# A change to a kernel

A Trainium2 kernel in Tile. Each change is traced through the code before it is run; then its result is given, and at the end why.

## The inputs

From the reference program:

~~~python
D_MODEL = 2048
BATCH = 1
SEQ = 256
DEPTH = 1
CHUNK = 64
MEM_LEN = 256
D_MIX = D_MODEL
D_POOL = D_MIX // 2
POOL_WINDOWS = (2, 4, 8, 16)
N_POOL_GROUPS = len(POOL_WINDOWS)
POOL_GROUP = D_POOL // N_POOL_GROUPS
D_GLA = D_MIX - D_POOL
GLA_HEADS = 4
GLA_DV = D_GLA // GLA_HEADS
GLA_DK = GLA_DV // 2
D_GLA_K = GLA_HEADS * GLA_DK
GLA_GATE_RANK = 16
GLA_GATE_TEMP = 16.0
XATTN_HEADS = 4
XATTN_HEAD_DIM = D_MODEL // XATTN_HEADS
D_FF = ((8 * D_MODEL // 3 + 255) // 256) * 256
RMS_EPS = 1e-6
IN_SPLITS = (D_POOL,
             D_POOL + D_GLA_K,
             D_POOL + 2 * D_GLA_K,
             D_POOL + 2 * D_GLA_K + D_GLA,
             D_POOL + 2 * D_GLA_K + 2 * D_GLA)
IN_COLS = D_POOL + 2 * D_GLA_K + 2 * D_GLA + GLA_GATE_RANK
kernel_name = "hymba_pool_gla_macaron_memxattn"
_drawn_inputs = setup_inputs
def setup_inputs(seed: int = 0) -> dict:
    key = jax.random.key(seed)
    ks = jax.random.split(key, 32)
    def dense(k, shape, fan_in):
        return jax.random.normal(k, shape, jnp.float32) * (fan_in ** -0.5)
    def gain(k, shape):
        return 1.0 + 0.02 * jax.random.normal(k, shape, jnp.float32)
    L = DEPTH
    return {
        "x": jax.random.normal(ks[0], (BATCH, SEQ, D_MODEL), jnp.float32),
        "mem": jax.random.normal(ks[1], (BATCH, MEM_LEN, D_MODEL), jnp.float32),
        "ffn1_norm": gain(ks[2], (L, D_MODEL)),
        "ffn1_w_gate": dense(ks[3], (L, D_MODEL, D_FF), D_MODEL),
        "ffn1_w_up": dense(ks[4], (L, D_MODEL, D_FF), D_MODEL),
        "ffn1_w_down": dense(ks[5], (L, D_FF, D_MODEL), D_FF),
        "mix_norm": gain(ks[6], (L, D_MODEL)),
        "w_in": dense(ks[7], (L, D_MODEL, IN_COLS), D_MODEL),
        "pool_w": dense(ks[8], (L, N_POOL_GROUPS, POOL_GROUP, POOL_GROUP), POOL_GROUP),
        "pool_scale": 1.0 + 0.1 * jax.random.normal(ks[9], (L, D_POOL), jnp.float32),
        "gla_w_a2": dense(ks[10], (L, GLA_GATE_RANK, D_GLA_K), GLA_GATE_RANK),
        "gla_b_a": 0.1 * jax.random.normal(ks[11], (L, D_GLA_K), jnp.float32),
        "gla_head_norm": gain(ks[12], (L, D_GLA)),
        "w_out": dense(ks[13], (L, D_MIX, D_MODEL), D_MIX),
        "xattn_norm": gain(ks[14], (L, D_MODEL)),
        "mem_norm": gain(ks[15], (L, D_MODEL)),
        "xattn_w_q": dense(ks[16], (L, D_MODEL, D_MODEL), D_MODEL),
        "xattn_w_kv": dense(ks[17], (L, D_MODEL, 2 * D_MODEL), D_MODEL),
        "xattn_w_o": dense(ks[18], (L, D_MODEL, D_MODEL), D_MODEL),
        "ffn2_norm": gain(ks[19], (L, D_MODEL)),
        "ffn2_w_gate": dense(ks[20], (L, D_MODEL, D_FF), D_MODEL),
        "ffn2_w_up": dense(ks[21], (L, D_MODEL, D_FF), D_MODEL),
        "ffn2_w_down": dense(ks[22], (L, D_FF, D_MODEL), D_FF),
        "final_norm": gain(ks[23], (D_MODEL,)),
    }
def setup_inputs(seed=0):
    import zlib
    import numpy as np
    out = dict(_drawn_inputs(seed))
    spreads = {}
    factors = {'ffn1_norm': 5.649,
     'mix_norm': 3.272,
     'gla_b_a': 3.692,
     'gla_head_norm': 8.0,
     'xattn_norm': 8.0,
     'mem_norm': 8.0,
     'ffn2_norm': 21.445,
     'final_norm': 8.263}
    for name, (base, spread) in spreads.items():
        noise = np.random.default_rng([zlib.crc32(name.encode()), seed]).standard_normal(out[name].shape)
        drawn = base * np.exp(spread * noise) if base else spread * noise
        out[name] = __import__('jax').numpy.asarray(drawn.astype(out[name].dtype))
    for name, factor in factors.items():
        out[name] = (out[name] * factor).astype(out[name].dtype)
    return out
~~~

## The kernel

This version passes the check below. Parts that the changes do not touch are left out, as marked.

~~~python
from contextlib import ExitStack
import concourse.bass as bass
import concourse.tile as tile
from concourse import mybir
from concourse.masks import make_identity
F32 = mybir.dt.float32
F32R = mybir.dt.float32r
AF = mybir.ActivationFunctionType
ALU = mybir.AluOpType
AX = mybir.AxisListType
PSUM = bass.MemoryType.PSUM
P = 128
D = 2048
S = 256
M = 256
FF = 5632
KT = D // P
NB = 512
CH = 64
H = 4
DK = 128
DV = 256
EPS = 1e-6
XHD = D // H
WINDOWS = (2, 4, 8, 16)
PAD = 16
G_FFN1, G_MIX, G_X, G_MEM, G_FFN2, G_PS, G_HN, G_BA, G_END = 0, 16, 32, 48, 64, 80, 88, 96, 100
class Stream:
    AHEAD = 2
    RAW = 3
    FIRST = 4
    def __init__(self):
        self.items = []
        self.units = []
        self.pending = []
    def _flush(self):
        due = [f for n, f in self.pending if n <= 0]
        self.pending = [(n, f) for n, f in self.pending if n > 0]
        self.items += [(None, f) for f in due]
    def op(self, f, after=0):
        self.pending.append((after, f))
        self._flush()
    def unit(self, load, f, split=None, prepare=None):
        self.items.append((len(self.units), f))
        self.units.append((load, split, prepare))
        self.pending = [(n - 1, h) for n, h in self.pending]
        self._flush()
    def emit(self, load, prepare, split):
        done, w, late = -1, {}, []
        for u, f in self.items:
            if u is None:
                f()
                continue
            ahead = 1 if u < self.FIRST else self.AHEAD
            while done < min(u + ahead, len(self.units) - 1):
                done += 1
                while late:
                    late.pop(0)()
                if done + 1 < len(self.units):
                    prepare(done + 1, self.units[done + 1][2])
                w[done], rest = split(done, self.units[done][1])
                def finish(done=done, rest=rest):
                    if rest:
                        rest()
                    if done + self.RAW < len(self.units):
                        load(done + self.RAW)
                if rest:
                    late.append(finish)
                else:
                    finish()
            f(*w.pop(u))
def build(ctx, tc, I, out):
    nc = tc.nc
    st = Stream()
    head = ctx.enter_context(tc.tile_pool(name="head", bufs=1))
    main = ctx.enter_context(tc.tile_pool(name="main", bufs=1))
    wpool = ctx.enter_context(tc.tile_pool(name="wpool", bufs=1))
    const = ctx.enter_context(tc.tile_pool(name="const", bufs=1))
    tmp = ctx.enter_context(tc.tile_pool(name="tmp", bufs=1))
    psum = ctx.enter_context(tc.tile_pool(name="psum", bufs=4, space=PSUM))
    scope = {"stack": None}
    def open_scope(name):
        def f():
            scope["stack"] = ExitStack()
            scope["pool"] = scope["stack"].enter_context(
                tc.tile_pool(name=name, bufs=1, reuse_waits="tile")
            )
        return f
    def close_scope():
        scope["stack"].close()
        scope["stack"] = None
    def ptile(name):
        return psum.tile([P, 2, NB], F32, tag="ps", name=name)
    def four(ps):
        return ps.rearrange("p a (b c) -> p (a b) c", c=S)
    cnt = [0]
    def uid(s):
        cnt[0] += 1
        return f"{s}{cnt[0]}"
    def ctile():
        return scope["pool"].tile([P, 2, S], F32, tag="c", name=uid("c"), bufs=2)
    def ttile():
        return scope["pool"].tile([P, 2, S], F32, tag="t", name=uid("t"), bufs=3)
    LINE = 32
    def whole_lines(pool, shape, dt, tag, name, bufs=1):
        n = 1
        for s in shape[1:]:
            n *= s
        t = pool.tile([shape[0], -(-n // LINE) * LINE], dt, tag=tag, name=name, bufs=bufs)[:, :n]
        if len(shape) == 3:
            t = t.rearrange("p (a b) -> p a b", b=shape[2])
        elif len(shape) == 4:
            t = t.rearrange("p (a b c) -> p a b c", b=shape[2], c=shape[3])
        return t
    def ctl(name, shape):
        return whole_lines(const, shape, F32, name, name)
    ident = head.tile([P, P], F32, tag="ident", name="ident")
    make_identity(nc, ident)
    ones = const.tile([P, P], F32, tag="ones", name="ones")
    nc.vector.memset(ones, 1.0)
    invc = ctl("invc", [P, PAD])
    for t in range(PAD):
        nc.gpsimd.memset(invc[:, t : t + 1], 1.0 / (t + 1))
    gains = ctl("gains", [P, G_END])
    Rcol = ctl("Rcol", [P, 2])
    Rm = ctl("Rm", [P, 2])
    ss = ctl("ss", [P, 2, 8])
    sums = ctl("sums", [P, 2])
    chain = ctl("chain", [P, 2, 8])
    dram = ctx.enter_context(tc.tile_pool(name="dram", bufs=1, space=bass.MemoryType.DRAM))
    X = [dram.tile([S, 2 * NB], F32, tag=f"X{b}", name=f"X{b}") for b in range(2)]
    xs = main.tile([P, KT, 2, S], F32R, tag="xs", name="xs")
    ys = main.tile([P, KT, 2, S], F32R, tag="ys", name="ys")
    def gcol(i):
        return gains[:, i : i + 1]
    def bc(r, n=2):
        return r.unsqueeze(1).to_broadcast([P, n, r.shape[1]])
    def f32(ap):
        return ap.bitcast(F32)
    def rsqrt(dst, sums, n, w):
        v, r = chain[:, 0, :w], chain[:, 1, :w]
        nc.vector.tensor_scalar(
            out=v, in0=sums, scalar1=0.25 / n, scalar2=0.25 * EPS, op0=ALU.mult, op1=ALU.add
        )
        nc.scalar.activation(r, v, AF.Sqrt)
        nc.vector.reciprocal(out=dst, in_=r)
        if w == 1:
            nc.vector.tensor_scalar(
                out=v, in0=v, scalar1=dst, scalar2=r, op0=ALU.mult, op1=ALU.add
            )
        else:
            nc.vector.tensor_tensor(out=v, in0=v, in1=dst, op=ALU.mult)
            nc.vector.tensor_tensor(out=v, in0=v, in1=r, op=ALU.add)
        nc.vector.reciprocal(out=dst, in_=v)
    def diagonal(col):
        d = scope["pool"].tile([P, P], F32, tag="diag", name=uid("diag"), bufs=4)
        nc.vector.tensor_scalar_mul(d, ident, col)
        return d
    def spread(ps, t, d):
        nc.tensor.matmul(ps[:, t * P : (t + 1) * P], ones, d, start=True, stop=True)
    def split_scaled(dst, kt, src, scale):
        hi = nc.scalar.activation(dst[:, kt, 0, :], src, AF.Copy, scale=scale)
        nc.vector.scalar_tensor_tensor(
            out=dst[:, kt, 1, :], in0=src, scalar=scale, in1=f32(dst[:, kt, 0, :]),
            op0=ALU.mult, op1=ALU.subtract,
        )
        return hi
    def split(hi, lo, src):
        nc.scalar.copy(hi, src)
        nc.vector.tensor_tensor(out=lo, in0=src, in1=f32(hi), op=ALU.subtract)
    def split_pair(dst, kt, src):
        split(dst[:, kt : kt + 2, 0, :], dst[:, kt : kt + 2, 1, :], src)
    def row_squares(src, c):
        for h in range(2):
            j = tmp.tile([P, S], F32, tag="j", name=uid("j"), bufs=2)
            nc.scalar.activation(j, src[h], AF.Square, accum_out=ss[:, h, c : c + 1])
    diag, rows = {}, {}
    def finish_norm(n, spread_too=True):
        nc.vector.tensor_reduce(out=sums, in_=ss[:, :, :n], axis=AX.X, op=ALU.add)
        rsqrt(Rcol, sums, D, 2)
        if spread_too:
            diag["R"] = [diagonal(Rcol[:, t : t + 1]) for t in range(2)]
    def spread_norm():
        ps = ptile(uid("ps"))
        for t in range(2):
            spread(ps[:, 0, :], t, diag["R"][t])
        R = rows["R"] = scope["pool"].tile([P, S], F32, tag="R", name=uid("R"))
        nc.vector.tensor_copy(R, ps[:, 0, :S])
    def joined(ps, dst, scale=None):
        c = ctile()
        nc.scalar.copy(c, ps[:, :, S:])
        nc.vector.tensor_tensor(out=dst, in0=ps[:, :, :S], in1=c, op=ALU.add)
        if scale is not None:
            nc.vector.tensor_tensor(out=dst, in0=dst, in1=bc(scale), op=ALU.mult)
    def block_a(srcs, act, evict, delays=(0, 1)):
        n_k = 4 * len(srcs)
        held = {}
        def unit(gi):
            def fn(wh, wl):
                if gi == 0:
                    held["ps"] = [ptile(uid("pa")) for _ in range(2)]
                wh, wl = (w.rearrange("p (k n) -> p k n", n=NB) for w in (wh, wl))
                for kk in range(4):
                    k = 4 * gi + kk
                    last = k == n_k - 1
                    a = act[:, k]
                    for n in range(4):
                        ps = held["ps"][n // 2][:, n % 2, :]
                        cols = slice(n * P, (n + 1) * P)
                        parts = [(ps, wh[:, kk, cols], a.rearrange("p a b -> p (a b)")),
                                 (ps[:, S:], wl[:, kk, cols], a[:, 0, :])]
                        if last:
                            parts.reverse()
                        for i, (o, w, x) in enumerate(parts):
                            nc.tensor.matmul(
                                o, w, x, start=k == 0 and i == 0, stop=last and i == 1
                            )
            return fn
        for gi, src in enumerate(srcs):
            st.unit(src, unit(gi))
        for p in range(2):
            st.op(lambda p=p: evict(p, held["ps"][p]), delays[p])
    def products(ps, act, k, h, wh, wl, first, last):
        tok = slice(h * P, (h + 1) * P)
        parts = [(act[:, k, 0, tok], wh), (act[:, k, 0, tok], wl), (act[:, k, 1, tok], wh)]
        for i, (a, w) in enumerate(parts):
            nc.tensor.matmul(ps, a, w, start=first and i == 0, stop=last and i == 2)
    def block_t(srcs, act, evict, delays=(0, 0)):
        n_k = 2 * len(srcs)
        held = {}
        def unit(gi):
            def fn(wh, wl):
                if gi == 0:
                    held["ps"] = [ptile(uid("pt")) for _ in range(2)]
                wh, wl = (w.rearrange("p (k j n) -> p k j n", j=2, n=NB) for w in (wh, wl))
                for j in range(2):
                    for kk in range(2):
                        k = 2 * gi + kk
                        for h in range(2):
                            products(held["ps"][j][:, h, :], act, k, h, wh[:, kk, j], wl[:, kk, j],
                                     k == 0, k == n_k - 1)
            return fn
# ... lines 243 to 246 left out
    def part_sums(act, ext, i, g):
        t = scope["pool"].tile([P, 4 * NB], F32, tag="T", name=uid("T"))
# ... lines 249 to 262 left out
    def add_weights(u, raw):
        t = scope["pool"].tile([P, 4 * NB], F32, tag="T", name=f"T{u}")
        w = raw.rearrange("p (b n) -> p b n", n=NB)
        v = t.rearrange("p (b n) -> p b n", n=NB)
        nc.vector.tensor_tensor(
            out=v[:, 0:2], in0=w[:, 1:3], in1=w[:, 0:1].to_broadcast([P, 2, NB]), op=ALU.add
        )
        nc.vector.tensor_tensor(out=v[:, 2], in0=v[:, 0], in1=w[:, 2], op=ALU.add)
        nc.vector.tensor_tensor(out=v[:, 3], in0=v[:, 2], in1=w[:, 3], op=ALU.add)
        return t
    def split_seven(u, raw, t):
        th, tl = (
            wpool.tile([P, 4 * NB], F32R, tag=n, name=f"{n}{u}", bufs=st.AHEAD + 1)
# ... lines 276 to 279 left out
        if True:
            r = [
                scope["pool"].tile([P, 3 * NB], F32R, tag=n, name=f"{n}{u}", bufs=2)
# ... lines 283 to 287 left out
    def seven(banks, act, ext, i, g, first, later, weights):
# ... lines 289 to 300 left out
        for n in order:
            (a, b), wh, wl = table[n]
            for j, (x, w) in enumerate(((a, wh), (a, wl), (b, wh))):
                nc.tensor.matmul(
                    banks[n], x, w, start=first and j == 0,
                    stop=not later and n in ("P1", "P5", "P6", "P7") and j == 2,
                )
    def block_s(srcs, act, ext, pairs, evict, delays=(0, 0)):
        held, n = {}, len(srcs)
        def open_banks():
            a, b, c, d = (ptile(uid("pt")) for _ in range(4))
            held["ps"] = (d, c)
            held["parts"] = (a, b)
            held["banks"] = {
                "P1": a[:, 0], "P6": a[:, 1], "P7": b[:, 0], "P5": b[:, 1],
                "P2": c[:, 0], "P4": c[:, 1], "P3": d[:, 0],
            }
        def unit_s(g):
            def fn(weights):
                if g == pairs[0]:
                    open_banks()
                seven(held["banks"], act, ext, pairs.index(g), g, g == pairs[0], g != pairs[-1],
                      weights)
            return fn
        def unit_p(g):
            def fn(wh, wl):
                wh, wl = (w.rearrange("p (k j n) -> p k j n", j=2, n=NB) for w in (wh, wl))
                for j in (1, 0):
                    for h in range(2):
                        for kk in range(2):
                            fresh = (j, h) == (0, 1) and g == min(set(range(n)) - set(pairs)) and kk == 0
                            products(held["ps"][j][:, h, :], act, 2 * g + kk, h, wh[:, kk, j],
                                     wl[:, kk, j], fresh, g == n - 1 and kk == 1)
            return fn
        def combine():
            e = held["e"] = scope["pool"].tile([P, 4, NB], F32, tag="sg", name=uid("sg"), bufs=2)
            a, b = held["parts"]
            nc.scalar.copy(e[:, 0], a[:, 0])
            nc.vector.tensor_tensor(out=e[:, 3], in0=a[:, 1], in1=e[:, 0], op=ALU.add)
            nc.vector.tensor_tensor(
                out=e[:, 1:3], in0=b, in1=e[:, 3:4].to_broadcast([P, 2, NB]), op=ALU.add
            )
            nc.vector.tensor_tensor(out=e[:, 3], in0=b[:, 1], in1=e[:, 1], op=ALU.add)
        def join(j):
            e = held["e"][:, 0:2] if j else held["e"][:, 2:4]
            nc.vector.tensor_tensor(
                out=e, in0=held["ps"][j], in1=e, op=ALU.add if j else ALU.subtract
            )
            evict(j, e)
# ... lines 350 to 360 left out
        held = {}
        def unit(gi):
            def fn(wh, wl):
                if gi == 0:
                    held["ps"] = ptile(uid("pb"))
                wh, wl = (w.rearrange("p (k n) -> p k n", n=NB) for w in (wh, wl))
                for kk in range(4):
                    k = 4 * gi + kk
                    for h in range(2):
                        products(held["ps"][:, h, :], act, k, h, wh[:, kk], wl[:, kk],
                                 k == 0, k == n_k - 1)
            return fn
# ... lines 373 to 375 left out
    def wload(dst, w, k0, n, n0, cols=NB):
        nc.sync.dma_start(
            dst, w[k0 * P : (k0 + n) * P, n0 : n0 + cols].rearrange("(k p) n -> p k n", p=P)
        )
    def wblock(w, n0, k0=0, nk=KT):
        def src(k):
            return lambda raw: wload(raw.rearrange("p (k n) -> p k n", n=NB), w, k, 4, n0)
        return [src(k0 + k) for k in range(0, nk, 4)]
# ... lines 384 to 386 left out
            def load(raw):
                raw = raw.rearrange("p (k n) -> p k n", n=2 * NB)
                if len(loaded) < 3:
                    for kk in range(2):
                        parts = (0, NB) if not loaded else (0,)
                        for c in parts:
                            n = 2 * NB // len(parts)
                            wload(raw[:, kk : kk + 1, c : c + n], w, k + kk, 1, n0 + c, n)
                            next(first_loads, None)
                else:
                    wload(raw, w, k, 2, n0, 2 * NB)
                loaded.append(1)
            return load
        return [src(k0 + k) for k in range(0, nk, 2)]
    def wtwo(wa, wb, n0, k0=0, nk=KT):
        def src(k):
            def load(raw):
                raw = raw.rearrange("p (k j n) -> p k j n", j=2, n=NB)
                for j, w in enumerate((wa, wb)):
                    wload(raw[:, :, j, :], w, k, 2, n0)
            return load
        return [src(k0 + k) for k in range(0, nk, 2)]
    def gain_columns(names, queue):
        t = rows["gain"] = scope["pool"].tile([P, P], F32, tag="gain", name=uid("gain"), bufs=2)
        nc.vector.memset(t, 0.0)
        for name, at, n in names:
            queue.dma_start(t[at : at + n, :], I[name].rearrange("o (k p) -> (o k) p", p=P))
    def turn_gains(lo, hi):
        ps = ptile(uid("pgain"))
        nc.tensor.transpose(ps[:, 0, :P], rows["gain"], ident)
        nc.vector.tensor_copy(gains[:, lo:hi], ps[:, 0, lo:hi])
    xrows = {}
    def x_tile(b):
        xrows[b] = scope["pool"].tile([P, 2, 2 * NB], F32, tag="sg", name=uid("x"), bufs=2)
        return xrows[b]
    def load_x(c):
        b = c // 4
        if c % 4 == 0:
            x_tile(b)
        at = (c % 4) * S
        nc.sync.dma_start(
            xrows[b][:, :, at : at + S],
            I["x"][0].rearrange("(h p) d -> p h d", p=P)[:, :, c * S : (c + 1) * S],
        )
    def first_load_order():
        for c in range(1, 8):
            load_x(c)
            yield
    first_loads = first_load_order()
    def x_cols(c, n):
        b = c // (2 * NB)
        return xrows[b][:, :, c - b * 2 * NB : c - b * 2 * NB + n]
    def x_chunk(c):
        v = ptile(uid("px"))[:, 0, :].rearrange("p (a b) -> p a b", a=2)
        k = 2 * c
        for j in range(2):
            for h in range(2):
                nc.tensor.transpose(
                    v[:, j, h * P : (h + 1) * P], x_cols((k + j) * P, P)[:, h], ident
                )
        for j in range(2):
            rows["hi", c] = split_scaled(xs, k + j, v[:, j, :], gcol(G_FFN1 + k + j))
    def x_squares(c):
        with tc.issue_after(rows["hi", c].ins):
            row_squares([x_cols(c * S, S)[:, h] for h in range(2)], c)
    def more_gains():
        gain_columns(
            [("mix_norm", G_MIX, 16), ("xattn_norm", G_X, 16), ("mem_norm", G_MEM, 16),
             ("ffn2_norm", G_FFN2, 16), ("pool_scale", G_PS, 8), ("gla_head_norm", G_HN, 8),
             ("gla_b_a", G_BA, 4)], nc.sync,
        )
    def fetch_x(b, src=None):
        t = x_tile(b)
        for h in range(2):
            rows_h = slice(h * P, (h + 1) * P)
            nc.sync.dma_start(
                t[:, h], X[b][rows_h, :] if src is None else src[rows_h, b * 2 * NB : (b + 1) * 2 * NB]
            )
    def store_x(b):
        for h in range(2):
            nc.sync.dma_start(X[b][h * P : (h + 1) * P, :], xrows[b][:, h])
    def residual(scale, b):
        def evict(j, ps):
            x = x_cols((2 * b + j) * NB, NB)
            nc.vector.scalar_tensor_tensor(
                out=x, in0=ps, scalar=scale, in1=x, op0=ALU.mult, op1=ALU.add
            )
            if j:
                store_x(b)
        return evict
    def fold(c, gain):
        v = four(ptile(uid("px")))
        x = x_cols(c * NB, NB)
        for j in range(4):
            for h in range(2):
                nc.tensor.transpose(
                    v[:, j, h * P : (h + 1) * P], x[:, h, j * P : (j + 1) * P], ident
                )
        for j in range(4):
            split_scaled(xs, 4 * c + j, v[:, j, :], gcol(gain + 4 * c + j))
        for h in range(2):
            q = tmp.tile([P, NB], F32, tag="j", name=uid("j"), bufs=2)
            nc.scalar.activation(q, x[:, h], AF.Square, accum_out=ss[:, h, c : c + 1])
    def into_x(w, act, scale, gain=None, k0=0, nk=KT, spread_too=True, src=None):
        for b in range(2):
            st.op(lambda b=b: fetch_x(b, src), 2)
            block_t(wwide(w, b * 2 * NB, k0, nk), act, residual(scale, b))
            if gain is not None:
                for j in range(2):
                    st.op(lambda c=2 * b + j: fold(c, gain), 1)
        if gain is not None:
            st.op(lambda: finish_norm(4, spread_too), 2)
            if spread_too:
                st.op(spread_norm, 3)
    FF_PARTS = ((0, 4), (4, 4), (8, 3))
    PAIRS = (0, 2, 4)
    def pair_sums(g, delay):
        def f():
            if g == PAIRS[0]:
                rows["xe"] = scope["pool"].tile(
                    [P, len(PAIRS), 2, 4, P], F32R, tag="xe", name=uid("xe")
                )
            part_sums(xs, rows["xe"], PAIRS.index(g), g)
        st.op(f, delay)
    class Ext:
        def __getitem__(self, i):
            return rows["xe"][i]
    def ffn(wg, wu, wd, down):
        gate = {}
        def hidden():
            e = scope["pool"].tile([P, 4, NB], F32, tag="sg", name=uid("sg"), bufs=2)
            return {0: e[:, 2:4], 1: e[:, 0:2]}
        def ev_gate(j, c, fresh):
            if fresh and fresh == 1 + j:
                gate["new"] = hidden()
            g = gate["new"][j] if fresh else c
            gate[j] = g
            for h in range(2):
                nc.scalar.activation(g[:, h, :], c[:, h, :], AF.Silu, scale=Rcol[:, h : h + 1])
        def ev_up(j, c):
            g = gate[j]
            for h in range(2):
                nc.vector.scalar_tensor_tensor(
                    out=g[:, h, :], in0=c[:, h, :], scalar=Rcol[:, h : h + 1], in1=g[:, h, :],
                    op0=ALU.mult, op1=ALU.mult,
                )
        def turn(g, k):
            v = four(ptile(uid("ph")))
            for i in range(4):
                for h in range(2):
                    nc.tensor.transpose(
                        v[:, i, h * P : (h + 1) * P], g[:, h, i * P : (i + 1) * P], ident
                    )
            split(ys[:, k : k + 4, 0, :], ys[:, k : k + 4, 1, :], v)
        for lo, n in FF_PARTS:
            for b in range(0, n - 1, 2):
                n0 = (lo + b) * NB
                if lo == b == 0:
                    block_t(wwide(wg, n0), xs, lambda j, ps: ev_gate(j, ps, 1))
                else:
                    block_s(wwide(wg, n0), xs, Ext(), PAIRS, lambda j, c: ev_gate(j, c, 0))
                block_s(wwide(wu, n0), xs, Ext(), PAIRS, ev_up)
                held = {}
                st.op(lambda held=held: held.update(gate))
                wait = PAIRS[-1] + 2 if b + 2 < n - 1 else 1
                for j in range(2):
                    st.op(lambda j=j, b=b, held=held: turn(held[j], 4 * (b + j)), wait)
            if n % 2:
                def both(j, ps):
                    if j:
                        ev_up(0, ps)
                    else:
                        ev_gate(0, ps, 1)
                block_t(wtwo(wg, wu, (lo + n - 1) * NB), xs, both)
                st.op(lambda n=n: turn(gate[0], 4 * (n - 1)), 1)
            down(wd, 4 * lo, 4 * n, lo + n == FF // NB)
    st.op(lambda: turn_gains(0, G_MIX))
    for c in range(8):
        st.op(lambda c=c: x_chunk(c), c - 1)
    for c in range(8):
        st.op(lambda c=c: x_squares(c), 6)
    st.op(lambda: finish_norm(8, False), 7)
    st.op(more_gains, 8)
    st.op(lambda: turn_gains(G_MIX, G_END), 20)
    def down_first(wd, k0, nk, last):
        into_x(wd, ys, 0.5, G_MIX if last else None, k0, nk, src=None if k0 else I["x"][0])
    for g in PAIRS:
        pair_sums(g, 5)
    ffn(I["ffn1_w_gate"][0], I["ffn1_w_up"][0], I["ffn1_w_down"][0], down_first)
    st.op(close_scope, 1)
    st.op(open_scope("s_mix"), 1)
    w_in = I["w_in"][0]
    mix = {}
    def mt(name, shape, tag=None, bufs=1):
        t = whole_lines(scope["pool"], shape, F32, tag or name, uid(name), bufs)
        mix[name] = t
        return t
    def mixer_constants():
        keep = mt("keep", [P, S])
        nc.gpsimd.memset(keep, 1.0)
        for c in range(S // CH):
            nc.gpsimd.memset(keep[:, c * CH : c * CH + 1], 0.0)
        wa2 = mt("wa2", [32, H * DK])
        for i in range(2):
            nc.sync.dma_start(wa2[16 * i : 16 * i + 16, :], I["gla_w_a2"][0])
    st.op(mixer_constants, 2)
    def m4():
        return scope["pool"].tile([P, 2 * 2 * (S + PAD)], F32, tag="m4", name=uid("m4"), bufs=3)
    def as_pad(t):
        return t[:, : 2 * (S + PAD)].rearrange("p (a b) -> p a b", a=2)
    def as_four(t):
        return t[:, : 4 * S].rearrange("p (a b) -> p a b", a=4)
    def ev_pool(b):
        def evict(p, ps):
            g = 2 * b + p
            w = WINDOWS[g]
            u, s0, s1 = (as_pad(m4()) for _ in range(3))
            L = S + PAD
            nc.gpsimd.memset(u[:, :, :PAD], 0.0)
            joined(ps, u[:, :, PAD:], rows["R"])
            src, dst, other, n = u, s0, s1, 1
            while n < w:
                lo = 2 * n - 1
                nc.vector.tensor_tensor(
                    out=dst[:, :, lo:L], in0=src[:, :, lo:L], in1=src[:, :, lo - n : L - n], op=ALU.add
                )
                src, dst, other, n = dst, other, dst, 2 * n
            nc.vector.scalar_tensor_tensor(
                out=src[:, :, PAD : PAD + w - 1], in0=src[:, :, PAD : PAD + w - 1], scalar=float(w),
                in1=bc(invc[:, : w - 1]), op0=ALU.mult, op1=ALU.mult,
            )
            nc.vector.scalar_tensor_tensor(
                out=src[:, :, PAD:], in0=src[:, :, PAD:], scalar=1.0 / w, in1=u[:, :, PAD:],
                op0=ALU.mult, op1=ALU.subtract,
            )
            split_pair(ys, 8 + 2 * g, src[:, :, PAD:])
        return evict
    def load_pool(raw):
        nc.sync.dma_start(
            raw.rearrange("p (g t d) -> p g t d", g=4, t=2),
            I["pool_w"][0].rearrange("g (t p) d -> p g t d", p=P),
        )
    def pool_unit(wh, wl):
        wh, wl = (w.rearrange("p (g t d) -> p g t d", g=4, t=2) for w in (wh, wl))
        for g in range(4):
            ps = ptile(uid("pp"))
            for dt in range(2):
                parts = [(w, ct, a) for ct in range(2) for w, a in ((wh, 0), (wl, 0), (wh, 1))]
                for n, (w, ct, a) in enumerate(parts):
                    nc.tensor.matmul(
                        ps[:, dt, :S], w[:, g, ct, dt * P : (dt + 1) * P],
                        ys[:, 8 + 2 * g + ct, a, :], start=n == 0, stop=n == 5,
                    )
            mix["pp", g] = ps
    def pool_out(g):
        for dt in range(2):
            split_scaled(ys, 2 * g + dt, mix["pp", g][:, dt, :S], gcol(G_PS + 2 * g + dt))
    def load_a(raw):
        nc.sync.dma_start(
            raw[:, : KT * 16].rearrange("p (k c) -> p k c", c=16),
            w_in[:, 8 * NB :].rearrange("(k p) c -> p k c", p=P),
        )
    def split_a(w, raw):
        src = raw[:, : KT * 16].rearrange("p (k c) -> p k c", c=16)
        v = w.rearrange("p (k c) -> p k c", c=P)
        nc.vector.tensor_scalar_mul(v, bc(ident, KT), 0.0)
        split(v[:, :, 0:16], v[:, :, 16:32], src)
    def a_unit(w):
        ps = mix["pa"] = ptile(uid("pa"))
        w = w.rearrange("p (k c) -> p k c", c=P)
        for k in range(KT):
            nc.tensor.matmul(
                ps[:, 0, :], w[:, k, :], xs[:, k].rearrange("p a b -> p (a b)"),
                start=k == 0, stop=k == KT - 1,
            )
    def ev_a():
        ps = mix["pa"]
        c = ctile()
        t = mt("aT", [32, S])
        nc.scalar.copy(c[:32, 0, :], ps[:32, 0, S:])
        nc.vector.tensor_tensor(out=t, in0=ps[:32, 0, :S], in1=c[:32, 0, :], op=ALU.add)
        nc.vector.tensor_tensor(out=t, in0=t, in1=rows["R"][:32, :], op=ALU.mult)
    def decay():
        v = four(ptile(uid("pz")))
        for h in range(H):
            nc.tensor.matmul(
                v[:, h, :], mix["wa2"][:, h * DK : (h + 1) * DK], mix["aT"], start=True, stop=True
            )
        z, e, cum = (as_four(m4()) for _ in range(3))
        for h in range(H):
            nc.scalar.activation(z[:, h, :], v[:, h, :], AF.Identity, bias=gcol(G_BA + h))
        nc.scalar.activation(e, z, AF.Abs)
        nc.scalar.activation(e, e, AF.Exp, scale=-1.0)
        nc.scalar.activation(e, e, AF.Ln, bias=1.0)
        nc.vector.scalar_tensor_tensor(
            out=z, in0=z, scalar=0.0, in1=e, op0=ALU.min, op1=ALU.subtract
        )
        for h in range(H):
            nc.vector.tensor_tensor_scan(
                out=cum[:, h, :], data0=mix["keep"], data1=z[:, h, :], initial=0.0,
# ... lines 687 to 689 left out
        E = mt("E", [P, 4 * 4])
# ... lines 691 to 700 left out
        F = mt("F", [P, 3, 4])
# ... lines 702 to 704 left out
    def ev_q(p, ps):
        if p == 0:
            mt("q", [P, H, S])
        q = mix["q"][:, 2 * p : 2 * p + 2, :]
        joined(ps, q)
        nc.vector.scalar_tensor_tensor(
            out=q, in0=q, scalar=DK ** -0.5, in1=bc(rows["R"]), op0=ALU.mult, op1=ALU.mult
        )
    def ev_k(p, ps):
        if p == 0:
            mt("k", [P, H, S])
        k = mix["k"][:, 2 * p : 2 * p + 2, :]
        joined(ps, k)
        nc.vector.tensor_tensor(out=k, in0=k, in1=mix["e"][:, 2 * p : 2 * p + 2, :], op=ALU.mult)
# ... lines 719 to 727 left out
        st.op(lambda g=g: pool_out(g))
    def ev_v(b):
        def evict(ps):
            if b == 0:
                mt("v", [P, 2, 2 * NB])
                s = mt("ST", [P, 2, S])
                nc.gpsimd.memset(s[64:128, 0, 0:CH], 0.0)
                nc.gpsimd.memset(s[64:128, 1, 2 * CH : 3 * CH], 0.0)
            for h in range(2):
                nc.scalar.activation(
                    mix["v"][:, h, b * NB : (b + 1) * NB], ps[:, h, :], AF.Copy, scale=Rcol[:, h : h + 1]
                )
        return evict
    def scores(h):
# ... lines 742 to 744 left out
        QD = m4()
        at = (0, 3 * CH, 5 * CH)
# ... lines 747 to 754 left out
        ps = ptile(uid("pq"))
        for j in range(4):
            part = slice((j % 2) * CH, (j % 2 + 1) * CH)
            rhs = QD[:, at[j] + j * CH : at[j] + S] if j < 3 else q[:, 3 * CH :]
            nc.tensor.matmul(
                ps[part, j // 2, j * CH : S], kd[:, j * CH : (j + 1) * CH], rhs, start=True, stop=True
            )
        s = mix["ST"]
# ... lines 763 to 765 left out
    def attend(h):
        s, v = mix["ST"], mix["v"]
        po = ptile(uid("po"))
        for vt in range(2):
            col = h * DV + vt * P
            nc.tensor.matmul(
                po[:, vt, :S], v[:, 0, col : col + P], s[:, 0, :], start=True, stop=False
            )
            nc.tensor.matmul(
                po[:, vt, 2 * CH : S], v[:, 1, col : col + P], s[:, 1, 2 * CH :], start=False, stop=True
            )
        if h % 2 == 0:
# ... lines 778 to 782 left out
    def head_squares(h):
        sq = mix["osq", h]
        nc.vector.tensor_tensor(out=sq[:, 0, :], in0=sq[:, 0, :], in1=sq[:, 1, :], op=ALU.add)
    def head_norms(b):
        pn = ptile(uid("pn"))
        for i in range(2):
            sq = mix["osq", 2 * b + i]
            for t in range(2):
                nc.tensor.matmul(
                    pn[:, 0, 2 * i + t : 2 * i + t + 1], sq[:, 0, t * P : (t + 1) * P],
                    ones[:, 0:1], start=True, stop=True,
                )
        r = mt("r", [P, 4])
        rsqrt(r, pn[:, 0, :4], DV, 4)
        mix["diag"] = [diagonal(r[:, i : i + 1]) for i in range(4)]
    def head_scale(b):
        ps = ptile(uid("ps"))
        for i in range(4):
            spread(ps[:, i // 2, :], i % 2, mix["diag"][i])
        for i in range(2):
            oz = mix["oz", b][:, 2 * i : 2 * i + 2, :]
            nc.vector.tensor_tensor(out=oz, in0=oz, in1=bc(ps[:, i, :S]), op=ALU.mult)
    def ev_g(b):
        def evict(p, ps):
            h = 2 * b + p
            t = ttile()
            joined(ps, t, rows["R"])
            nc.scalar.activation(t, t, AF.Silu)
            for vt in range(2):
                nc.vector.scalar_tensor_tensor(
                    out=t[:, vt, :], in0=mix["oz", b][:, 2 * p + vt, :], scalar=gcol(G_HN + 2 * h + vt),
                    in1=t[:, vt, :], op0=ALU.mult, op1=ALU.mult,
                )
            split_pair(ys, 8 + 2 * h, t)
# ... lines 817 to 824 left out
        st.op(lambda b=b: head_norms(b), 4)
        st.op(lambda b=b: head_scale(b), 5)
# ... lines 827 to 829 left out
    st.op(open_scope("s_x"), 1)
    xa = {}
    def xt(name, shape, dt=F32, tag=None, bufs=1):
        t = whole_lines(scope["pool"], shape, dt, tag or name, uid(name), bufs)
        xa[name] = t
        return t
    def mem_in():
        for h in range(2):
            t = xt(f"mem{h}", [P, D], tag="kv", bufs=2)
            nc.sync.dma_start(t, I["mem"][0, h * P : (h + 1) * P, :])
    def mem_norm():
        for c in range(8):
            row_squares([xa[f"mem{h}"][:, c * S : (c + 1) * S] for h in range(2)], c)
        nc.vector.tensor_reduce(out=sums, in_=ss, axis=AX.X, op=ALU.add)
        rsqrt(Rm, sums, D, 2)
        for h in range(2):
            nc.vector.tensor_scalar_mul(xa[f"mem{h}"], xa[f"mem{h}"], Rm[:, h : h + 1])
    def mem_fold(c):
        v = four(ptile(uid("tm")))
        for j in range(4):
            for h in range(2):
                nc.tensor.transpose(
                    v[:, j, h * P : (h + 1) * P],
                    xa[f"mem{h}"][:, c * NB + j * P : c * NB + (j + 1) * P], ident,
                )
        for j in range(4):
            split_scaled(xs, 4 * c + j, v[:, j, :], gcol(G_MEM + 4 * c + j))
    st.op(mem_in, 2)
    st.op(mem_norm, 6)
    into_x(I["w_out"][0], ys, 1.0, G_X)
    w_q, w_kv, w_o = I["xattn_w_q"][0], I["xattn_w_kv"][0], I["xattn_w_o"][0]
    def ev_Q(h):
        def evict(p, ps):
            t = ttile()
            joined(ps, t, rows["R"])
            split_pair(ys, 4 * h + 2 * p, t)
        return evict
    def ev_K(p, ps):
        if p == 0:
            xt("K", [P, 4, 2, M], F32R, tag="kv", bufs=2)
        t = ttile()
        joined(ps, t)
        split_pair(xa["K"], 2 * p, t)
    def ev_V(ps):
        V = xt("V", [P, 2, 2, XHD], F32R, tag="kv", bufs=2)
        split(V[:, :, 0, :], V[:, :, 1, :], ps)
    def logits(h):
        ps = ptile(uid("pl"))
        for t in range(2):
            tok = slice(t * P, (t + 1) * P)
            parts = [(d, a, b) for d in range(4) for a, b in ((0, 0), (0, 1), (1, 0))]
            for i, (d, a, b) in enumerate(parts):
                nc.tensor.matmul(
                    ps[:, t, :M], ys[:, 4 * h + d, a, tok], xa["K"][:, d, b, :],
                    start=i == 0, stop=i == 11,
                )
        scale = XHD ** -0.5
        nm, sm = xt("nm", [P, 2]), xt("sm", [P, 2])
        nc.vector.tensor_reduce(out=nm, in_=ps[:, :, :M], axis=AX.X, op=ALU.max)
        nc.vector.tensor_scalar_mul(nm, nm, -scale)
        pr = xt("P", [P, 2, M])
        for t in range(2):
            nc.scalar.activation(
                pr[:, t, :], ps[:, t, :M], AF.Exp, scale=scale, bias=nm[:, t : t + 1],
                accum_out=sm[:, t : t + 1],
            )
        nc.vector.reciprocal(out=sm, in_=sm)
        for t in range(2):
            nc.vector.tensor_scalar_mul(pr[:, t, :], pr[:, t, :], sm[:, t : t + 1])
    def probs(h):
        ps = ptile(uid("pt"))
        for mtile in range(2):
            for t in range(2):
                nc.tensor.transpose(
                    ps[:, mtile, t * P : (t + 1) * P], xa["P"][:, t, mtile * P : (mtile + 1) * P], ident
                )
        PT = xt("PT", [P, 2, 2, S], F32R)
        split(PT[:, :, 0, :], PT[:, :, 1, :], ps[:, :, :S])
    def values(h):
        for p in range(2):
            ps = ptile(uid("pv"))
            for d in range(2):
                col = slice((2 * p + d) * P, (2 * p + d + 1) * P)
                parts = [(m, a, b) for m in range(2) for a, b in ((0, 0), (0, 1), (1, 0))]
                for i, (m, a, b) in enumerate(parts):
                    nc.tensor.matmul(
                        ps[:, d, :S], xa["V"][:, m, a, col], xa["PT"][:, m, b, :],
                        start=i == 0, stop=i == 5,
                    )
            split_pair(ys, 4 * h + 2 * p, ps[:, :, :S])
    for h in range(H):
        if h == H - 1:
            for c in range(4):
                st.op(lambda c=c: mem_fold(c), c + 2)
        block_a(wblock(w_q, h * NB), xs, ev_Q(h))
    for h in range(H):
        block_a(wblock(w_kv, h * NB), xs, ev_K)
        st.op(lambda h=h: logits(h), 2)
        st.op(lambda h=h: probs(h), 3)
        block_b(wblock(w_kv, D + h * NB), xs, ev_V)
        st.op(lambda h=h: values(h), 1)
    into_x(w_o, ys, 1.0, G_FFN2, spread_too=False)
    st.op(close_scope, 1)
    st.op(open_scope("s_ffn2"), 1)
    fin = {}
    def last_gain():
        fin["gB"] = scope["pool"].tile([P, D], F32, tag="T", name="gB")
        nc.sync.dma_start(fin["gB"], I["final_norm"].partition_broadcast(P))
    def down_last(wd, k0, nk, last):
        if last:
            down_end(wd, k0, nk)
        else:
            into_x(wd, ys, 0.5, None, k0, nk)
    def down_end(wd, k0, nk):
        acc_ps, kept = {}, []
        def mm(b, k, h, wh, wl):
            wh, wl = (w.rearrange("p (k j n) -> p k j n", j=2, n=NB) for w in (wh, wl))
            for j in range(2):
                nb = 2 * b + j
                if nb not in acc_ps:
                    acc_ps[nb] = ptile(uid("pe"))
                for kk in range(2):
                    products(acc_ps[nb][:, h, :], ys, k + kk, h, wh[:, kk, j], wl[:, kk, j],
                             k + kk == 0, k + kk == nk - 1)
                if k == nk - 2:
                    end_evict(nb, h)
        def unit(b, k):
            def fn(wh, wl):
                for h in range(2):
                    mm(b, k, h, wh, wl)
            return fn
        def end_unit(b):
            def fn(wh, wl):
                kept.append((wh, wl))
                mm(b, nk - 2, 0, wh, wl)
            return fn
        def end_evict(nb, h):
            cols = slice(nb * NB, (nb + 1) * NB)
            if h == 0:
                t = scope["pool"].tile([P, 3 * NB], F32, tag=("xh", "xl")[nb % 2], name=uid("O"), bufs=2)
                fin[nb] = t[:, : 2 * NB].rearrange("p (h n) -> p h n", h=2)
            xn, o = x_cols(nb * NB, NB)[:, h], fin[nb][:, h]
            nc.vector.scalar_tensor_tensor(
                out=xn, in0=acc_ps[nb][:, h, :], scalar=0.5, in1=xn, op0=ALU.mult, op1=ALU.add
            )
            nc.scalar.activation(o, xn, AF.Square, accum_out=ss[:, h, nb : nb + 1])
            if nb < 3 or h == 0:
                nc.gpsimd.tensor_tensor(out=o, in0=xn, in1=fin["gB"][:, cols], op=ALU.mult)
        def row_factor(h):
            nc.vector.tensor_reduce(out=sums[:, h : h + 1], in_=ss[:, h, :4], axis=AX.X, op=ALU.add)
            rsqrt(Rcol[:, h : h + 1], sums[:, h : h + 1], D, 1)
        def finish(h, c, engine=None):
            cols = slice(c * NB, (c + 1) * NB)
            x, o, r = fin[c][:, h], x_cols(c * NB, NB)[:, h], Rcol[:, h : h + 1]
            if h == 1 and c == 3:
                nc.vector.scalar_tensor_tensor(
                    out=o, in0=o, scalar=r, in1=fin["gB"][:, cols], op0=ALU.mult, op1=ALU.mult
                )
            elif engine is nc.scalar:
                nc.scalar.activation(o, x, AF.Copy, scale=r)
            else:
                nc.vector.tensor_scalar_mul(o, x, r)
            nc.sync.dma_start(out[0, h * P : (h + 1) * P, cols], o)
        def second_half():
            row_factor(0)
            finish(0, 0, nc.scalar)
            finish(0, 3)
            mm(0, nk - 2, 1, *kept[0])
            finish(0, 1, nc.scalar)
            finish(0, 2)
            mm(1, nk - 2, 1, *kept[1])
            row_factor(1)
            for c in range(4):
                finish(1, c, nc.scalar if c == 1 else None)
        def ready_sqrt():
            tc.keep_in_program_order(nc.scalar.activation(sums, Rcol, AF.Sqrt))
        st.op(ready_sqrt, 8)
        st.op(last_gain, 2)
        for b in range(2):
            st.op(lambda b=b: fetch_x(b), 1 + 2 * b)
        for b in range(2):
            for i, src in enumerate(wwide(wd, b * 2 * NB, k0, nk - 2)):
                st.unit(src, unit(b, 2 * i))
        for b in range(2):
            st.unit(wwide(wd, b * 2 * NB, k0 + nk - 2, 2)[0], end_unit(b))
        st.op(second_half)
    for n, g in enumerate(PAIRS):
        pair_sums(g, 3 + n)
    ffn(I["ffn2_w_gate"][0], I["ffn2_w_up"][0], I["ffn2_w_down"][0], down_last)
    st.op(close_scope)
    raws, summed = {}, {}
    def prepare(u, f):
        if f:
            summed[u] = f(u, raws[u])
    def load(u):
        raws[u] = wpool.tile([P, 4 * NB], F32, tag="raw", name=f"raw{u}", bufs=st.RAW)
        st.units[u][0](raws[u])
    def split_unit(u, own):
        raw = raws.pop(u)
        if own is split_seven:
            return split_seven(u, raw, summed.pop(u))
        parts = [
            wpool.tile([P, 4 * NB], F32R, tag=t, name=f"{t}{u}", bufs=st.AHEAD + 1)
            for t in (("wh",) if own else ("wh", "wl"))
        ]
        if own:
            own(parts[0], raw)
            return parts, None
        hi, lo = parts
        step = {0: NB, 1: 2 * NB, 2: 2 * NB}.get(u, 4 * NB)
        for c in range(0, 4 * NB, step):
            part = slice(c, c + step)
            split(hi[:, part], lo[:, part], raw[:, part])
        return (hi, lo), None
    open_scope("s_ffn1")()
    load_x(0)
    gain_columns([("ffn1_norm", G_FFN1, 16)], nc.scalar)
    for u in range(st.RAW):
        load(u)
    st.emit(load, prepare, split_unit)
_INS = ['x', 'mem', 'ffn1_norm', 'ffn1_w_gate', 'ffn1_w_up', 'ffn1_w_down', 'mix_norm', 'w_in',
# ... lines 1051 to 1053 left out
_OUT = (1, S, D)
def program(shapes):
    import concourse.bacc as _bacc
    nc = _bacc.Bacc("TRN2", target_bir_lowering=False, num_devices=1)
    args = {
        name: nc.dram_tensor(f"in_{name}", shapes[name], F32, kind="ExternalInput").ap()
        for name in _INS
    }
    out = nc.dram_tensor("out", _OUT, F32, kind="ExternalOutput").ap()
    with tile.TileContext(nc, schedule_with_timeline_sim=True) as tc, ExitStack() as ctx:
        build(ctx, tc, args, out)
    return nc
def kernel(**inputs):
    import numpy as _np
    from concourse.bass_utils import run_bass_kernel_spmd as _run
    arrays = {f"in_{name}": _np.ascontiguousarray(inputs[name]) for name in _INS}
    nc = program({name: arrays[f"in_{name}"].shape for name in _INS})
    r = _run(nc, [arrays], core_ids=[0])
    return r.results[0]["out"]
~~~

## The check

Each version is built for the chip and then run in the instruction-level simulator with its race detector on. The run must end, and the outputs must be finite and agree with the reference within bounds. A version can fail by a data race, a semaphore race, a deadlock, NaN or inf, wrong values, a read of memory that it has not written, or a refusal by the build. The simulator fills memory that was never written with NaN and refuses most reads of bytes that still belong to an earlier tile. Tile gives a tile its slot at its first write; tiles of one tag take their slots in the order in which the code first writes them, while other ready work may be reordered; a deadlock over slots is found when the kernel is built. The race detector takes semaphore waits and drains, with what follows from them, as order. Queue order serves between TensorE's matmuls and transposes, except in the row-tile case below; on another engine it does not order a compute instruction's write after an earlier compute instruction's read, whatever the distance. It also counts as data races, when nothing orders them, two engines on one PSUM bank and 32-partition quadrant, reads included; two matmuls from different row tiles of one tiling mode into one bank and quadrant; and two Pool instructions in which different Q7 cores both read or both write the same 16 partitions, the cores being counted from each operand's start partition. A wait on an engine's compute instruction covers its earlier compute instructions. Most reads of SBUF or PSUM bytes last written under another tensor's name are refused, padding included.

## Change 1, to the kernel above

~~~diff
--- before.py
+++ after.py
@@ -69,8 +69,24 @@
                 else:
                     finish()
             f(*w.pop(u))
+class Ordered:
+    def __init__(self, tc, engine):
+        self.tc, self.engine = tc, engine
+    def __getattr__(self, name):
+        f = getattr(self.engine, name)
+        def call(*args, **kw):
+            return self.tc.keep_in_program_order(f(*args, **kw))
+        return call
+class Engines:
+    def __init__(self, tc):
+        self.nc, self.ordered = tc.nc, False
+        self.pinned = {n: Ordered(tc, getattr(tc.nc, n)) for n in ("vector", "scalar")}
+    def __getattr__(self, name):
+        if name in ("vector", "scalar") and self.ordered:
+            return self.pinned[name]
+        return getattr(self.nc, name)
 def build(ctx, tc, I, out):
-    nc = tc.nc
+    nc = Engines(tc)
     st = Stream()
     head = ctx.enter_context(tc.tile_pool(name="head", bufs=1))
     main = ctx.enter_context(tc.tile_pool(name="main", bufs=1))
@@ -115,7 +131,7 @@
     def ctl(name, shape):
         return whole_lines(const, shape, F32, name, name)
     ident = head.tile([P, P], F32, tag="ident", name="ident")
-    make_identity(nc, ident)
+    make_identity(tc.nc, ident)
     ones = const.tile([P, P], F32, tag="ones", name="ones")
     nc.vector.memset(ones, 1.0)
     invc = ctl("invc", [P, PAD])
@@ -511,8 +527,13 @@
     class Ext:
         def __getitem__(self, i):
             return rows["xe"][i]
+    def ordered(on):
+        def f():
+            nc.ordered = on
+        return f
     def ffn(wg, wu, wd, down):
         gate = {}
+        st.op(ordered(True), 8)
         def hidden():
             e = scope["pool"].tile([P, 4, NB], F32, tag="sg", name=uid("sg"), bufs=2)
             return {0: e[:, 2:4], 1: e[:, 0:2]}
@@ -567,12 +588,13 @@
         st.op(lambda c=c: x_squares(c), 6)
     st.op(lambda: finish_norm(8, False), 7)
     st.op(more_gains, 8)
-    st.op(lambda: turn_gains(G_MIX, G_END), 20)
+    st.op(lambda: turn_gains(G_MIX, G_END), 22)
     def down_first(wd, k0, nk, last):
         into_x(wd, ys, 0.5, G_MIX if last else None, k0, nk, src=None if k0 else I["x"][0])
     for g in PAIRS:
         pair_sums(g, 5)
     ffn(I["ffn1_w_gate"][0], I["ffn1_w_up"][0], I["ffn1_w_down"][0], down_first)
+    st.op(ordered(False))
     st.op(close_scope, 1)
     st.op(open_scope("s_mix"), 1)
     w_in = I["w_in"][0]
@@ -937,6 +959,7 @@
         nc.sync.dma_start(fin["gB"], I["final_norm"].partition_broadcast(P))
     def down_last(wd, k0, nk, last):
         if last:
+            st.op(ordered(False), 2)
             down_end(wd, k0, nk)
         else:
             into_x(wd, ys, 0.5, None, k0, nk)
~~~

### Trace

1. The diff, hunk by hunk.
 - `Ordered` and `Engines`: a wrapper that passes the result of vector and scalar calls through `tc.keep_in_program_order` while `ordered` is true.
 - `nc = Engines(tc)`: every later `nc.` goes through it.
 - `make_identity(tc.nc, ident)`: the helper receives the real object.
 - `ordered(on)` and `st.op(ordered(True), 8)` at the head of `ffn`.
 - `turn_gains(G_MIX, G_END)` moves from 20 to 22: one tile of PSUM tag `ps`, and `gains`.
 - `st.op(ordered(False))` after the first ffn.
 - `st.op(ordered(False), 2)` before `down_end`.
 No tile, shape, operand or semaphore is added by hand.

2. Does the wrapper itself work? `__init__` sets `self.nc`, `ordered` and `pinned` before any missing attribute is looked up, so `__getattr__` does not recurse. `nc.tensor`, `nc.sync` and `nc.gpsimd` fall to `getattr(self.nc, name)`. `Ordered` needs only a call that gives an instruction, as in the older line `tc.keep_in_program_order(nc.scalar.activation(sums, Rcol, AF.Sqrt))`.

3. Is a result lost if `keep_in_program_order` returns nothing? The results used are `rows["hi", c]`, in `tc.issue_after(rows["hi", c].ins)`, and the one in `ready_sqrt`, for which see step 4. `x_chunk(c)` has delay c - 1, at most 6, and `x_squares` has 6. The flag rises after the eighth unit, unit 7. Those results come from the raw engine.

4. Identity tests and queues. `gain_columns(..., nc.scalar)` runs before `st.emit`, flag false. `engine is nc.scalar` runs in `second_half`, after the flag fell at delay 2 of the last down part. It compares the same underlying attribute as before. `ready_sqrt` has delay 8 and also comes after the fall, so nothing is pinned twice.

5. What can pinning break? True data dependencies point backward in program order, so pinning adds no cycle with them. A slot wait can point forward: a new tile needs an older tile whose last reader is written later in the code. If that reader is vector or scalar and something pinned ahead of it waits on the new tile, the engine stops for ever. The main tags used while the flag is up are followed for that.

6. Tags `wh`, `wl`, three slots. At unit u, `done` reaches u + 2, so `wh(u+2)` takes the slot of `wh(u-1)`, whose matmuls `f` has already issued. Tag `raw`, three slots: `load(done + self.RAW)` is in `finish`, after `rest()`. The reader of `raw(done)` is therefore earlier in the code.

7. Tag `T`, one slot. `prepare(done + 1)` writes T(done+1) ahead of `split(done)`. If two adjacent units were sevens, T(done) would be read after T(done+1) is first written, and pinning would lock. PAIRS is (0, 2, 4), and `unit_p` takes g = 1 as its first fresh group and g = n - 1 as last, which fits natural order. The queuing lines of `block_s` are left out. In that order T(done-1) is read by `split(done-1)` or, if that leaves a `rest`, by the `rest`, and `while late: late.pop(0)()` stands before `prepare`. For units 8, 9, 10: at done = 9 T8 has been read, then T10 is written. `part_sums` also uses T, at delays 3 to 5, before the flag rises.

8. Tags `xh`, `xl`, two slots. Unit 12's tiles are written at u = 10 before `f(10)`; the others alive are unit 10's, since unit 8's matmuls are issued. Unit 16's are written at u = 14, after `f(12)`. No forward release.

9. Tag `ps`, four slots, first ffn. Block_t uses units 0-7 and its two tiles are evicted after 7. `open_banks` takes all four at unit 8, and `join` frees them after 15. The gate block opens four at unit 16. The old delay 20 would put `turn_gains` after unit 19, before `combine`: its transpose would wait for a slot freed only by `combine`, while its pinned `tensor_copy` would stand ahead of `combine`. That would be a cycle; the change uses 22, which means after unit 21.

10. Is `combine` before that point? Group 4 is unit 20. The line that queues `combine` is left out. With no delay it follows unit 20 and frees a and b. A delay of one would place it behind items already pending for after unit 21. The older `wait = PAIRS[-1] + 2` puts `turn` at exactly the same point, after unit 21, which suggests that a and b are meant to be free by then. At that flush the order is pgain, turn 0, turn 1. Banks c and d are held; pgain takes one slot, turn 0 the other, turn 1 a slot released by an earlier copy. That holds without a forward release.

11. Tag `ps`, middle and last trips. With `wait` 6 the same pattern recurs in the second part (up ends at unit 63, turn after 69, gate's group 4 at 68). With `wait` 1 the next block is block_t with two tiles, leaving two for the turns. Down evictions have delay 0, so they come before the next `open_banks` at unit 48.

12. Tag `sg`, two slots. x0 and x1 are last read by `x_squares` after unit 5. `hidden` (third tile) comes after 7, up's e (fourth) after 12, freed after 15. Gate's e (fifth), after 20, takes the fourth's slot, while `hidden` lives until `turn` after 21. Up's e (sixth), after 28, takes the slot of `hidden`. The gate tile is turned after 32, and `fetch_x` follows after 33, then 41. In part two, e after 52 needs x0, stored after 39. For gate at 68 the free slot is the previous up's; at 76 the turned gate's. In the third part both e tiles are finished one unit into `wtwo`, well before `hidden` at its end. No forward release.

13. Are the gain columns late at 22? They are loaded after unit 7, and G_MIX is first used by `fold` in the last down part of ffn1; the rest later still. `gain` has two slots and no third tile. In the second ffn the flag rises after eight units and falls after two units of `down_end`; `ordered(False)` is queued ahead of `last_gain`, so gB and the `xh`/`xl` output tiles are not pinned.

14. Races and values: the operands and arithmetic are unchanged, pinning only narrows the order, and Tile still tracks dependencies through the same underlying instructions.

15. Forecast. The riskiest new access is pgain's slot after unit 21, with its pinned copy. It closes on `combine` following unit 20, as the unchanged `wait = PAIRS[-1] + 2` implies; the remaining risk is a deadlock in unseen queuing lines. A pass is expected.

Verdict before the run: it passes the check (chance of passing: 86 in 100).

### Result

The version passed the check. It also gave the right result on a Trainium2 chip.

## Why change 1 passed

A near version deadlocked:

~~~text
DeadlockException: Deadlock detected!
Tile pgain46_965 (needed by I-966, InstMatmult from kernel.py::432) is waiting for a slot of tag 'ps' of pool 'psum' (bufs=4); all of that tag's slots are held by pt42_845, pt43_846, pt44_847, pt45_848.
Tile raw25_972 (needed by I-973, InstDMACopy from kernel.py::393) is waiting for a slot of tag 'raw' of pool 'wpool' (bufs=3); all of that tag's slots are held by raw22_878, raw23_912, raw24_939.
If the tiles on a line above must be live at the same time, raise bufs= for their tag or give some of them another tag.
  line 1093, in kernel: nc = program({name: arrays[f"in_{name}"].shape for name in _INS})
[cut]
~~~

From that version to this one:

~~~diff
--- before.py
+++ after.py
@@ -589,5 +589,5 @@
     st.op(lambda: finish_norm(8, False), 7)
     st.op(more_gains, 8)
-    st.op(lambda: turn_gains(G_MIX, G_END), 20)
+    st.op(lambda: turn_gains(G_MIX, G_END), 22)
     def down_first(wd, k0, nk, last):
         into_x(wd, ys, 0.5, G_MIX if last else None, k0, nk, src=None if k0 else I["x"][0])
~~~

The deciding place is the slot wait of `turn_gains(G_MIX, G_END)`. `open_banks` takes all four `ps` slots at unit 16, the first unit of the second gate block. Delay 20 runs `turn_gains` after unit 19. Its transpose then needs a fifth tile, and its `nc.vector.tensor_copy(gains[:, lo:hi], ps[:, 0, lo:hi])` is pinned ahead of the vector work written later. That later work includes `combine`, the last reader of the two tiles in `held["parts"]`.

The near run shows this: `pgain46_965` waits while `pt42_845`, `pt43_846`, `pt44_847` and `pt45_848` hold every slot. `raw25_972` waits as well. Its load follows the split of raw 22, and that split's pinned vector instruction very likely stands behind the same copy.

Delay 22 puts `turn_gains` after unit 21. Group 4 of the block is unit 20, so `combine` is most likely written before it. The line that queues `combine` is left out, but the pass and `wait = PAIRS[-1] + 2`, which puts `turn` after unit 21 too, agree with this.

The rule comes from the code and the message: a pinned instruction must not wait for a slot whose release is pinned later on the same engine. The wrapper changes no operand or arithmetic.

The trace in hindsight. The forecast was right, and steps 9 and 10 decided it. Step 9 derived the cycle at delay 20 that the near version's message reports. One detail there is false: "`join` frees them after 15". Of the four PSUM tiles, `join` reads only those in `held["ps"]`, c and d; a and b are last read by `combine`. Step 10 itself relies on that split.

The unit counts recount correctly: turn after 21, then 69 against group 4 at 68. Step 5 considers only a vector or scalar last reader; a reader on another engine can also be held up behind pinned work.

Steps 7 and 10 rested on left-out queuing lines, as did the group 4 timing in steps 11 and 12. The pass settles the doubt about pgain's slot after unit 21, and that no other slot cycle exists.

To carry over. When a change pins vector and scalar instructions to program order, find for each new tile taken inside the pinned span where the last reader of the slot it needs is written. If that reader comes later on the same pinned engine than the new tile's own pinned reader, the build deadlocks.
